# A change to a kernel

A Trainium2 kernel in raw Bass. Each change is traced through the code before it is run; then its result is given, and at the end why.

## The inputs

From the reference program:

~~~python
D_MODEL = 1024
BATCH = 1
SEQ = 1024
DEPTH = 1
DEC_BATCH = 8
DEC_SEQ = 8
PAST_LEN = 256
PAGE_SIZE = 128
D_MIX = D_MODEL
D_CONV = D_MIX // 2
CONV_W = 3
N_HEADS = 8
HEAD_DIM = (D_MIX - D_CONV) // N_HEADS
N_IDX_HEADS = 8
IDX_DIM = 64
TOPK_MAX = 256
Q_BLOCK = 128
ROPE_THETA = 10000.0
N_MEM = 256
MEM_HEADS = 4
MEM_HEAD_DIM = D_MODEL // MEM_HEADS
D_FF = 2816
EPS = 1e-6
ATTN_SCALE = HEAD_DIM ** -0.5
MEM_SCALE = MEM_HEAD_DIM ** -0.5
IDX_SCALE = (N_IDX_HEADS * IDX_DIM) ** -0.5
PROJ_SIZES = (D_CONV, D_CONV, D_CONV, N_HEADS * HEAD_DIM, N_HEADS * HEAD_DIM, N_HEADS * HEAD_DIM, N_IDX_HEADS * IDX_DIM, IDX_DIM, N_IDX_HEADS)
D_IN = 3 * D_CONV + 3 * N_HEADS * HEAD_DIM + N_IDX_HEADS * IDX_DIM + IDX_DIM + N_IDX_HEADS
kernel_name = 'hybrid_conv_dsa_memory_convffn_step'
~~~

The reference program's inputs, by name, type and shape:

~~~text
x_prompt: float32 [1, 1024, 1024]
x_sample: float32 [8, 8, 1024]
cache_k: float32 [1, 20, 128, 8, 64]
cache_v: float32 [1, 20, 128, 8, 64]
cache_idx_k: float32 [1, 20, 128, 64]
state_conv_mix: float32 [1, 8, 2, 512]
state_conv_ffn: float32 [1, 8, 2, 2816]
cache_mem_k: float32 [1, 8, 256, 4, 256]
cache_mem_v: float32 [1, 8, 256, 4, 256]
page_table: int32 [8, 2]
mem_prompt: float32 [1, 256, 1024]
g_mix: float32 [1, 1024]
w_in: float32 [1, 1024, 3656]
conv_mix_w: float32 [1, 3, 512]
q_norm_g: float32 [1, 64]
k_norm_g: float32 [1, 64]
w_out: float32 [1, 1024, 1024]
g_mem: float32 [1, 1024]
g_mem_src: float32 [1, 1024]
w_q_mem: float32 [1, 1024, 1024]
w_kv_mem: float32 [1, 1024, 2048]
mq_norm_g: float32 [1, 256]
mk_norm_g: float32 [1, 256]
w_o_mem: float32 [1, 1024, 1024]
g_ffn: float32 [1, 1024]
w_gu: float32 [1, 1024, 5632]
conv_ffn_w: float32 [1, 3, 2816]
conv_ffn_b: float32 [1, 2816]
w_down: float32 [1, 2816, 1024]
~~~

## The kernel

This version passes the check below. Parts that the changes do not touch are left out, as marked.

~~~python
from contextlib import ExitStack
import math
import numpy as np
import concourse.bass as bass
from concourse import mybir
F32 = mybir.dt.float32
# ... lines 7 to 12 stand in the diff
P = 128
D = 1024
KT = D // P
SEQ = 1024
DEC_B, DEC_T = 8, 8
NS = DEC_B * DEC_T
T = SEQ + NS
NT = 9
NB = SEQ // P
# ... lines 22 to 24 left out
H, HD = 8, 64
DA = H * HD
DC = 512
NC_T = DC // P
D_IN = 3656
MH, MD = 4, 256
# ... lines 31 to 33 left out
TOPK = 256
S_KEYS = PAST + DEC_T
TOPK_S = S_KEYS // 4
EPS = 1e-6
ATT_SCALE = HD ** -0.5
# ... lines 39 to 53 stand in the diff
def token_chunks():
    return [(0, 512), (512, 512), (1024, NS)]
def x_group(j):
    return j if j < 3 else 2 + j // 3
def topk_cols(i):
    return sum((k + 1) * P for k in range(2, i))
def build(nc, io):
    ctx = ExitStack()
    with ctx:
        sems = {}
        on = {}
# ... lines 65 to 81 left out
        def sem(name):
            name = on.get(name, (name, 0))[0]
            if name not in sems:
                sems[name] = ctx.enter_context(nc.semaphore(name))
            return sems[name]
# ... lines 87 to 95 left out
        gb = sb("gb", [P, D], F32)
# ... lines 97 to 105 left out
        pts = sb("pts", [1, DEC_B * NPG], I32)
        m8 = sb("m8", [P, 8], F32)
        sizes = [("XA", 2 * KT * T * 2), ("H", NT * D * 4), ("QK", 2 * KT * T * 2), ("QI", 4 * T * 4),
                 ("KI", T * 4), ("CT", 2 * NC_T * T * 2), ("W", 49152), ("SP", 4416)]
        off, at = {}, 0
        for name, size in sizes:
            off[name] = at
# ... lines 113 to 119 stand in the diff
            if dt != F32:
                v = v.bitcast(dt)
            if len(shape) == 2:
                v = v.rearrange("p (a b) -> p a b", a=shape[0])
            if len(shape) == 3:
                v = v.rearrange("p (a b c) -> p a b c", a=shape[0], b=shape[1])
            return v
        PS = ctx.enter_context(nc.psum_tensor("PS", [P, 8, 512], F32))
        xa_hi, xa_lo = view("XA", 0, [KT, T], F16), view("XA", KT * T * 2, [KT, T], BF16)
        xb_hi, xb_lo = view("QK", 0, [KT, T], F16), view("QK", KT * T * 2, [KT, T], BF16)
        ct_hi, ct_lo = view("CT", 0, [NC_T, T], F16), view("CT", NC_T * T * 2, [NC_T, T], BF16)
        h = view("H", 0, [NT, D])
        v_hi, v_lo = view("H", 0, [NT, DA], F16), view("H", NT * DA * 2, [NT, DA], BF16)
        v_f32 = gb[:, :].rearrange("p (a b) -> p a b", a=2)
        work = view("H", NT * DA * 4, [4224])
        work_s = view("H", NT * DA * 4 + 4224 * 4, [S_KEYS + 8], parts=NS)
        q_hi, q_lo = view("QK", 0, [4, SEQ], F16), view("QK", 8192, [4, SEQ], BF16)
        k_hi, k_lo = view("QK", 16384, [4, SEQ], F16), view("QK", 24576, [4, SEQ], BF16)
        qT_s, kT_s = view("QK", 32768, [4, NS]), view("QK", 33792, [4, NS])
        qi2 = view("QI", 0, [H, SEQ], F16)
        qiT_s = view("QI", H * SEQ * 2, [4, NS])
        ki_hi, ki_lo = view("KI", 0, [SEQ], F16), view("KI", SEQ * 2, [SEQ], F16)
        kiT_s = view("KI", SEQ * 4, [NS])
# ... lines 143 to 146 left out
        squares = view("KI", 0, [512])
        relu = view("CT", 0, [2, SEQ])
# ... lines 149 to 151 left out
        sum_h = view("H", 8448 + 2048, [DEC_B, NS], parts=NS)
        w_relu = view("H", 8448 + 4096, [2, S_KEYS], parts=NS)
        w_sel = view("H", 8448 + 4096 + 2112, [NS], parts=NS)
        w_ht = view("H", 8448 + 4096 + 2112 + 256, [DEC_B], parts=NS)
        c_tt = view("H", 8448 + 4096 + 2112 + 288, [NS], parts=NS)
        c_bb = view("H", 8448 + 4096 + 2112 + 544, [DEC_B], parts=NS)
# ... lines 158 to 161 left out
        tap2 = view("SP", 0, [CW])
        u_state = view("H", NT * DA * 4 + 4224 * 4 + 1088, [NC_T, 18])
        att_sum = view("H", NT * DA * 4 + 4224 * 4 + 1088 + 288, [2, 2, H])
        logit = view("QI", 0, [3, SEQ])
        pT_hi = view("QI", 12288, [2, NB, P], F16)
        pT_lo = view("QI", 16384, [2, NB, P], BF16)
        att_n = gb[:, 0:512]
        kpage = view("SP", 0, [2, DA])
        vpage = gb[:, :].rearrange("p (a b) -> p a b", a=2)
        q_ht = view("QI", 0, [4, DEC_B, NS])
        sel = view("QI", 8192, [DEC_B, NS], parts=NS)
        p_s = view("QI", 10240, [2, S_KEYS], parts=NS)
        pT_s = view("QI", 12352, [2, 3 * NS])
        v_new = view("QI", 13888, [2, DA], parts=DEC_T)
        kTb = view("XA", KT * T * 2 + NC_T * T * 2, [2, 4 * S_KEYS])
        xm_hi, xm_lo = view("QI", 8192, [KT, NMEM], F16), view("QI", 12288, [KT, NMEM], BF16)
        g_src = view("SP", 0, [D])
        memx = view("QI", 0, [2, D])
# ... lines 180 to 182 left out
        mv0 = view("XA", NC_T * T * 2, [2, D])
        mkT = view("QI", 0, [KT, NMEM])
        mv = view("QI", 8192, [2, D])
# ... lines 186 to 189 left out
        mlog = view("CT", 0, [2, D])
# ... lines 191 to 198 left out
        mp_s = view("W", 48128, [NMEM], parts=NS)
        st_mix = view("QK", 0, [DC], parts=20)
        st_ffn = view("QK", 2048, [DFF], parts=20)
        ffn_hi = view("H", 0, [FT, T], F16)
# ... lines 203 to 207 left out
        fw_hi = view("H", fbase + 4448 * 3 + 8192, [2, 2, KT * P], F16)
# ... lines 209 to 211 left out
        dw_hi = view("XA", 0, [2, FT * 256], F16)
# ... lines 213 to 216 left out
        w_hi = [view("W", 16384 + 8192 * k, [KT, 512], F16) for k in range(2)]
# ... lines 218 to 220 left out
        class Weights:
# ... lines 222 to 227 left out
            def load(self, e, n):
                src, width = self.chunks[n]
                for half in range(2):
                    if n >= 1:
                        e.wait_ge(sem(self.n("lo")), upto(self.n("lo"), 2 * (n - 1) + half + 1))
                    parts = src if isinstance(src, list) else [src]
                    c = 0
                    for k, part in enumerate(parts):
# ... lines 236 to 252 left out
            def split_lo(self, e, n, halves=(0, 1)):
                src, width = self.chunks[n]
                for half in halves:
                    e.wait_ge(sem(self.n("hi")), upto(self.n("hi"), 2 * n + half + 1))
                    e.tensor_tensor(w_lo[n % 2][:, 4 * half:4 * half + 4, 0:width], wst[half][:, :, 0:width],
                                    w_hi[n % 2][:, 4 * half:4 * half + 4, 0:width],
                                    ALU.subtract).then_inc(self.s("lo"), 1)
# ... lines 260 to 265 left out
        A = Weights("wa", [(w_in[:, QIB:QIB + 512], 512), (w_in[:, KIB:D_IN], D_IN - KIB)]
                    + [([w_in[:, g * DC + f * P:g * DC + (f + 1) * P] for g in range(3)], 3 * P)
# ... lines 268 to 276 left out
        class Norm:
            def __init__(self, name, tiles, src, hi, lo, ready, junk=None, gain=None):
                self.junk = junk
                self.gain = gb if gain is None else gain
# ... lines 281 to 287 left out
            def act_root(self, e, j):
# ... lines 289 to 291 left out
                if self.junk is None:
# ... lines 293 to 295 left out
                else:
                    out = self.junk[0:n, :]
                e.activation(out, self.src(j), ACT.Square,
                             accum_out=stat[0:n, j:j + 1]).then_inc(self.s("ss"), 1)
                e.wait_ge(sem(self.n("ss")), upto(self.n("ss"), j + 1))
                e.activation(stat[0:n, 16 + j:17 + j], stat[0:n, j:j + 1], ACT.Sqrt, bias=eps[0:n, :],
                             scale=1.0 / D).then_inc(self.s("rt"), 1)
            def dve_norm(self, e, j, out):
# ... lines 304 to 307 left out
                e.scalar_tensor_tensor(out(j), self.src(j), stat[0:n, 32 + j:33 + j], self.gain[0:n, :],
                                       ALU.mult, ALU.mult).then_inc(self.s("xn"), 1)
            def pe_turn(self, e, j, out):
# ... lines 311 to 313 left out
                if self.junk is not None and j >= 2:
# ... lines 315 to 319 left out
            def parts(self, j):
# ... lines 321 to 324 left out
            def act_hi(self, e, j):
                e.wait_ge(sem(self.n("tp")), upto(self.n("tp"), j + 1))
                t, hi, lo = self.parts(j)
                e.activation(hi, t, ACT.Copy).then_inc(self.s("hi"), 1)
            def dve_lo(self, e, j):
                e.wait_ge(sem(self.n("hi")), upto(self.n("hi"), j + 1))
                t, hi, lo = self.parts(j)
                e.tensor_tensor(lo, t, hi, ALU.subtract).then_inc(self.s("lo"), 1)
        tiles = [rows(j) for j in range(NT)]
        N1 = Norm("n1", tiles, lambda j: h[0:rows(j), j, :], xa_hi, xa_lo,
                  lambda e, j: e.wait_ge(sem(f"x_ld{x_group(j)}"), 16 if j < 3 else 48),
                  view("QK", 13312, [D]))
# ... lines 337 to 342 left out
        def dram_rows(pair, j):
            return pair[0][j * P:(j + 1) * P, :] if j < NB else pair[1]
        ITEMS = [(c, j) for c in (A_QI, A_KI, A_Q, A_K) for j in range(NT)]
        NI = len(ITEMS)
        NI1 = 2 * NT
        STORED = [k for k, (c, j) in enumerate(ITEMS) if c in (A_KI, A_K)]
# ... lines 349 to 351 left out
            return len([m for m in STORED if m % 3 == k % 3 and m < k])
        def split_items(L):
            return len([k for k in range(L) if ITEMS[k][1] < NB])
        DOTS = [(i, hh) for i in range(2, NB) for hh in range(H)]
# ... lines 356 to 361 stand in the diff
            return 2 * (m % 2) + ((m // 2) % 2 if ATT[m][0] < 4 else 0)
        UNITS, units_of, out_unit = [], {}, {}
        for m in range(NA + 4):
            if 2 <= m < NA + 2:
# ... lines 366 to 370 left out
            if m >= 4 and ATT[m - 4][1] == H - 1:
                out_unit[ATT[m - 4][0]] = len(UNITS)
                UNITS.append(("out", ATT[m - 4][0]))
        B_KV, B_OUT, B_Q = 0, 4, 6
# ... lines 375 to 385 stand in the diff
        def down_store(e, c):
            for j in range(NT):
                n = c * NT + j
                e.wait_ge(sem("down_ev"), n + 1)
                dstv = io["o_yp"][0, j * P:(j + 1) * P, c * 256:(c + 1) * 256] if j < NB else ys[:, c * 256:(c + 1) * 256]
                e.dma_start(dstv, outb[0:rows(j), n % 4, :]).then_inc(sem(f"y_st{n % 4}"), 16)
        @block.sync
        def _(e):
# ... lines 394 to 398 left out
            for j in range(NT):
                e.dma_start(h[0:rows(j), j, :], dram_rows([io["x_prompt"][0], xs], j)).then_inc(sem(f"x_ld{x_group(j)}"), 16)
                if j == 0:
                    first(gb[:, :], io["g_mix"].broadcast_to([P, D]))
# ... lines 403 to 443 left out
            for n, page in enumerate(pages):
# ... lines 445 to 481 left out
            e.wait_ge(sem("s2_tp"), NI)
# ... lines 483 to 487 left out
            e.wait_ge(sem("mixst_ev"), 1)
            e.dma_start(io["o_cmp"][0, 0], mixst[16:18, :]).then_inc(sem("st_out"), 16)
            e.dma_start(io["o_cms"][0].rearrange("b t d -> (b t) d"), mixst[0:16, :]).then_inc(sem("st_out"), 16)
# ... lines 491 to 493 left out
            for b in range(1, DEC_B):
# ... lines 495 to 497 left out
                if b == DEC_B - 1:
                    e.wait_ge(sem("kb_tp"), DEC_B * NPG)
                    e.dma_start(g_src[:, :], io["g_mem_src"].broadcast_to([P, D])).then_inc(sem("g_ld"), 16)
                    e.wait_ge(sem("sa_qk"), DEC_B)
                    for j in range(2):
                        e.dma_start(memx[:, j, :], io["mem_prompt"][0, j * P:(j + 1) * P, :]).then_inc(sem("memx_ld"), 16)
# ... lines 504 to 524 left out
            e.dma_start(gb[:, :], io["g_mem"].broadcast_to([P, D])).then_inc(sem("g_ld"), 16)
# ... lines 526 to 530 left out
            for s in range(NB + 2):
# ... lines 532 to 538 left out
                if s == 0:
                    e.wait_ge(sem("q7_mm"), upto("q7_mm", 2 * NT))
                    e.wait_ge(sem("n2_xn"), upto("n2_xn", NT))
                    e.dma_start(gb[:, :], io["g_ffn"].broadcast_to([P, D])).then_inc(sem("g_ld"), 16)
# ... lines 543 to 584 left out
            e.dma_start(io["o_cfp"][0, 0], ffnst[16:18, :]).then_inc(sem("st_out"), 16)
            e.dma_start(io["o_cfs"][0].rearrange("b t d -> (b t) d"), ffnst[0:16, :]).then_inc(sem("st_out"), 16)
            e.wait_ge(sem("st_out"), 64)
# ... lines 588 to 622 left out
        def _(e):
# ... lines 624 to 721 left out
            e.wait_ge(sem("s4_ev"), len(L4))
            project_items(NI1, NI)
            e.wait_ge(sem("s2_raw"), NI)
            e.wait_ge(sem("s2_te"), NI)
            e.wait_ge(sem("s2_lo"), split_items(NI))
# ... lines 727 to 729 left out
            t.then_inc(sem("mixst_tp"), 1)
# ... lines 731 to 739 left out
            def sample_scores(b):
# ... lines 741 to 749 left out
                mm.then_inc(sem("sa_qk"), 1)
# ... lines 751 to 773 left out
            e.wait_ge(sem("topk"), 1)
# ... lines 775 to 784 left out
            e.wait_ge(sem("mixst_ev"), 1)
# ... lines 786 to 989 left out
            e.wait_ge(sem("ma_lo"), upto("ma_lo", NB))
# ... lines 991 to 1004 left out
            for f in range(FT):
                for g in range(2):
# ... lines 1007 to 1010 left out
                    for t, (t0, tn) in enumerate(token_chunks()):
# ... lines 1012 to 1045 left out
        def _(e):
            def copy(out, in_, name, **kw):
                e.activation(out, in_, ACT.Copy, **kw).then_inc(sem(name), 1)
            e.wait_ge(sem("eps"), 1)
            A.split_hi(e, 0)
            def project_items(first, end):
                for step in range(first, end + 5):
# ... lines 1053 to 1057 left out
                    if first <= L < end:
# ... lines 1059 to 1063 left out
                        if L >= NI1:
                            e.activation(raws[1][0:n, L % 3, 0:w], PS[0:n, L % 2, 0:w], ACT.Copy)
                            for hh in range(H):
                                d = slice(hh * HD, (hh + 1) * HD)
                                c0 = 48 + H * (L % 2) + hh
                                x = e.activation(squares[0:n, d], PS[0:n, L % 2, d], ACT.Square,
                                                 accum_out=stat[0:n, c0:c0 + 1])
# ... lines 1071 to 1075 left out
                            e.activation(stat[0:n, 64 + c0:72 + c0], stat[0:n, 48 + c0:56 + c0], ACT.Sqrt,
                                         bias=eps[0:n, :], scale=1.0 / HD).then_inc(sem("s2_rt"), 1)
# ... lines 1078 to 1082 left out
                    if first <= q < end:
# ... lines 1084 to 1087 left out
                        if c in (A_Q, A_K) and j == NB:
# ... lines 1089 to 1091 left out
                        elif j == NB:
# ... lines 1093 to 1104 left out
                if m >= 2:
                    e.wait_ge(sem("s3_acc"), m - 1)
                n = (DOTS[m][0] + 1) * P
                e.activation(relu[:, m % 2, 0:n], PS[:, 2 * (m % 2):2 * (m % 2) + 2, :]
                             .rearrange("p a b -> p (a b)")[:, 0:n], ACT.Relu).then_inc(sem("s3_relu"), 1)
# ... lines 1110 to 1116 stand in the diff
                    e.wait_ge(sem("s4_mm"), x + 1)
                    if j >= 2:
                        e.wait_ge(sem(f"v_st{j % 2}"), 16 * (j // 2))
                        e.wait_ge(sem("v_lo"), j - 1)
                    copy(v_f32[0:n, j % 2, :], PS[0:n, x % 8, :], "v_f32")
# ... lines 1122 to 1134 left out
                if t == 2 and g == 2:
                    e.wait_ge(sem("conv_u"), f + 1)
                    for tap, out in enumerate((cc_s, ch_s, tap2)):
                        copy(out[:, 0:CW], u_s[:, tap:tap + CW], "conv_t", scale=mix_sw[:, f, 16 + tap:17 + tap])
# ... lines 1139 to 1144 stand in the diff
            copy(mixst[:, :], PS[0:18, 7, :], "mixst_ev")
            def sample_keys(b):
                for pg in range(NPG):
                    e.wait_ge(sem("kb_tp"), 2 * b + pg + 1)
                    if pg == 0 and b >= 2:
                        e.wait_ge(sem("sa_qk"), b - 1)
                    copy(kTb[:, b % 2, :].rearrange("p (a b) -> p a b", b=S_KEYS)[:, :, pg * PAGE:(pg + 1) * PAGE],
                         PS[:, 2 + pg, :].rearrange("p (a b) -> p a b", b=P), "kb_ev")
            for b in range(DEC_B + 1):
# ... lines 1154 to 1159 left out
                if b < DEC_B:
# ... lines 1161 to 1163 left out
                    e.activation(p_s[:, b % 2, :], PS[0:NS, b % 2, 0:S_KEYS], ACT.Exp, bias=sat_st[:, 1, b:b + 1],
                                 scale=ATT_SCALE, accum_out=sat_st[:, 2, b:b + 1]).then_inc(sem("sa_exp"), 1)
                if b >= 1:
                    q = b - 1
                    e.wait_ge(sem("sa_tt"), q + 1)
                    if q >= 2:
# ... lines 1170 to 1175 stand in the diff
            for j in range(2):
                NM.act_root(e, j)
            for j in range(2):
                NM.act_hi(e, j)
            for it in range(8):
                c, j = it // 2, it % 2
                e.wait_ge(sem("mkv_mm"), it + 1)
                if c < 2:
                    copy(mraw[:, it, :], PS[:, it % 4, :], "mkv_ev")
                    e.wait_ge(sem("mk_ss"), upto("mk_ss", it + 1))
                    e.activation(stat[:, 72:74], stat[:, 64:66], ACT.Sqrt, bias=eps[:, :],
                                 scale=1.0 / MD).then_inc(sem("mk_rt"), 1)
# ... lines 1188 to 1199 left out
            for m in range(NA + 4):
# ... lines 1201 to 1216 left out
                if m < NA:
# ... lines 1218 to 1220 left out
                    e.activation(logit[:, m % 3, 0:n], logit[:, m % 3, 0:n], ACT.Exp, bias=att_st[:, m % 3, 1:2],
                                 scale=ATT_SCALE, accum_out=att_sum[:, i % 2, 0, hh:hh + 1]).then_inc(sem("at_exp"), 1)
# ... lines 1223 to 1233 left out
            for L in range(len(L6) + 2):
# ... lines 1235 to 1246 left out
                if L < len(L6):
                    e.wait_ge(sem("q7_ss"), upto("q7_ss", L + 1))
                    e.activation(stat[0:n, 72:74], stat[0:n, 64:66], ACT.Sqrt, bias=eps[0:n, :],
                                 scale=1.0 / MD).then_inc(sem("q7_rt"), 1)
# ... lines 1251 to 1257 left out
            for j in range(NB + 2):
                hh = j // 2 - 1
                if j % 2 == 0 and j >= 2:
# ... lines 1261 to 1263 left out
                    e.activation(mp_s[:, :], PS[0:NS, 7, 0:NMEM], ACT.Exp, bias=sat_st[:, 1, hh:hh + 1],
                                 scale=MEM_SCALE, accum_out=sat_st[:, 2, hh:hh + 1]).then_inc(sem("ms_exp"), 1)
                if j < NB:
# ... lines 1267 to 1269 left out
                if j < NB:
# ... lines 1271 to 1273 left out
                    for hh in range(MH):
                        x = e.activation(mlog[:, j % 2, hh * NMEM:(hh + 1) * NMEM],
                                         PS[:, hh // 2, (hh % 2) * NMEM:(hh % 2 + 1) * NMEM], ACT.Exp,
                                         bias=mat_st[:, j % 2, 1, hh:hh + 1], scale=MEM_SCALE,
                                         accum_out=mat_st[:, j % 2, 2, hh:hh + 1])
                    x.then_inc(sem("ma_exp"), 1)
                if 1 <= j <= NB:
# ... lines 1281 to 1286 left out
                if j % 2 == 1 and j >= 3:
                    hh = (j - 3) // 2
                    e.wait_ge(sem("mvb_used"), (hh + 1) * DEC_B)
                    copy(xb_hi[:, 2 * hh:2 * hh + 2, SEQ:T],
# ... lines 1291 to 1331 left out
            for f in range(FT):
# ... lines 1333 to 1343 left out
                e.activation(conv_s[:, f % 2, 0:CW], conv_s[:, f % 2, 0:CW], ACT.Silu,
                             bias=ffn_sw[:, f, 19:20]).then_inc(sem("f_silu"), 1)
# ... lines 1346 to 1362 left out
        def _(e):
            cnt = [0]
            def link(ins):
                chain(e, ins, "dve", cnt)
            e.memset(eps[:, :], EPS).then_inc(sem("eps"), 1)
            e.wait_ge(sem("first"), 16 * FIRSTS)
            def head_norm(L, n, v, heads, width, gain, tmp, s_ss, s_rt, last):
                vh = v.rearrange("p (a d) -> p a d", d=width)
                link(e.tensor_tensor(tmp[0:n, :], v, v, ALU.mult))
                e.tensor_reduce(stat[0:n, 64:64 + heads], tmp[0:n, :].rearrange("p (a d) -> p a d", d=width), AX.X,
                                ALU.add).then_inc(sem(s_ss), 1)
                e.wait_ge(sem(s_rt), upto(s_rt, L + 1))
                link(e.reciprocal(stat[0:n, 80:80 + heads], stat[0:n, 72:72 + heads]))
                link(e.tensor_tensor(vh, vh, stat[0:n, 80:80 + heads][:, :, None].broadcast_to([n, heads, width]),
                                     ALU.mult))
                e.tensor_tensor(vh, vh, gain[:, None, :].broadcast_to([n, heads, width]), ALU.mult
                                ).then_inc(sem(last), 1)
            def project_item(L):
# ... lines 1381 to 1384 left out
                if L >= NI1:
# ... lines 1386 to 1388 left out
                    link(e.reciprocal(stat[0:n, 80:80 + H], stat[0:n, c0:c0 + H]))
                    link(e.tensor_tensor(vh, vh, stat[0:n, 80:80 + H][:, :, None].broadcast_to([n, H, HD]),
                                         ALU.mult))
                    e.tensor_tensor(vh, vh, qkg[0:n, int(c == A_K), :][:, None, :].broadcast_to([n, H, HD]), ALU.mult
# ... lines 1393 to 1401 left out
                e.tensor_tensor(rope1[0:n, 0:w].rearrange("p (a d) -> p a d", d=32), r, cs, ALU.mult)
                e.scalar_tensor_tensor(t2[:, :, 0, :], rr[:, :, 1, :], -1.0, sn, ALU.mult, ALU.mult)
                link(e.tensor_tensor(t2[:, :, 1, :], rr[:, :, 0, :], sn, ALU.mult))
# ... lines 1405 to 1408 left out
                if c == A_KI:
                    link(e.tensor_scalar(iwt[0:n, j, :], raw[0:n, L % 3, HD:HD + H], IDX_SCALE, None, ALU.mult))
                    link(e.tensor_tensor(roped[0:n, L % 3, HD:2 * HD], rope1[0:n, 0:w], rope2[0:n, 0:w], ALU.add))
                e.tensor_tensor(roped[0:n, L % 3, 0:w], rope1[0:n, 0:w], rope2[0:n, 0:w], ALU.add
                                ).then_inc(sem("s2_roped"), 1)
                e.wait_ge(sem("s2_roped"), L + 1)
            def item_lo(L):
                c, j = ITEMS[L]
                if j == NB:
# ... lines 1418 to 1420 left out
                if c in (A_Q, A_K):
                    hi, lo = {A_Q: (q_hi, q_lo), A_K: (k_hi, k_lo)}[c]
                    e.tensor_tensor(lo[:, :, tcols(j)], bank, hi[:, :, tcols(j)], ALU.subtract
                                    ).then_inc(sem("s2_lo"), 1)
                elif c == A_KI:
                    e.tensor_tensor(ki_lo[:, tcols(j)], bank[:, 0, :], ki_hi[:, tcols(j)], ALU.subtract
                                    ).then_inc(sem("s2_lo"), 1)
                else:
                    for odd in range(2):
                        x = e.tensor_tensor(other_half(odd)[:, :, tcols(j)], bank[HD * odd:HD * (odd + 1)],
                                            own_half(odd)[:, :, tcols(j)], ALU.subtract)
# ... lines 1432 to 1443 left out
            e.tensor_tensor(w_sel[:, :].rearrange("p (a b) -> p a b", b=DEC_T),
                            c_tt[:, :].rearrange("p (a b) -> p a b", b=DEC_T),
                            iwt[0:NS, NB, :][:, :, None].broadcast_to([NS, H, DEC_T]), ALU.mult
                            ).then_inc(sem("w_sel"), 1)
            for m in range(ND):
# ... lines 1449 to 1451 left out
                out = work[:, topk_cols(i):topk_cols(i) + n]
                src, w = relu[:, m % 2, 0:n], iwt[:, i, hh:hh + 1]
                if hh == 0:
                    x = e.tensor_scalar(out, src, w, None, ALU.mult)
                else:
                    x = e.scalar_tensor_tensor(out, src, w, out, ALU.mult, ALU.add)
                x.then_inc(sem("s3_acc"), 1)
                e.wait_ge(sem("s3_acc"), m + 1)
                if hh == H - 1:
                    d = work[:, topk_cols(i) + i * P:topk_cols(i) + n]
                    link(e.tensor_tensor(d, d, mask01[:, P:2 * P], ALU.add))
            e.wait_ge(sem("w_mm"), 1)
            link(e.tensor_copy(w_ht[:, :], PS[0:NS, 0, 0:DEC_B]))
            for b in range(DEC_B):
# ... lines 1466 to 1468 left out
                e.tensor_scalar(w_relu[:, b % 2, :], PS[0:NS, 1 + b % 2, 0:S_KEYS], 0.0, w_ht[:, b:b + 1],
                                ALU.max, ALU.mult).then_inc(sem("w_relu"), 1)
# ... lines 1471 to 1473 left out
            e.tensor_tensor(work_s[:, PAST:S_KEYS], PS[0:NS, 3, PAST:S_KEYS], smask[0:NS, :], ALU.add
                            ).then_inc(sem("ws_ev"), 1)
            e.wait_ge(sem("ws_ev"), 1)
            def take(v, n, left):
                link(e.max(m8[0:n, :], v))
                if left < 8:
                    link(e.memset(m8[0:n, left:8], NEG))
                link(e.match_replace(v, m8[0:n, :], v, NEG))
            def marked(v):
                e.tensor_scalar(v, v, NEG, MASKED, ALU.not_equal, ALU.mult).then_inc(sem("topk"), 1)
# ... lines 1484 to 1513 stand in the diff
                                ).then_inc(sem("sa_nm"), 1)
                e.wait_ge(sem("sa_exp"), b + 1)
# ... lines 1516 to 1522 stand in the diff
            turn(ROUNDS_TOKENS)
            e.wait_ge(sem("g_ld"), 16)
            for j in range(2):
                NM.dve_norm(e, j, lambda j: memx[:, j, :])
            for j in range(2):
                NM.dve_lo(e, j)
            turn(ROUNDS_KEYS)
            for it in range(4):
                e.wait_ge(sem("mkv_ev"), it + 1)
                head_norm(it, P, mraw[:, it, :], 2, MD, mqkg[:, 1, :], mtmp, "mk_ss", "mk_rt", "mk_out")
                turn(ROUNDS_MEMORY)
            turn(ROUNDS_VALUES)
            e.wait_ge(sem("st_out"), 32)
            e.wait_ge(sem("mk_st"), 64)
            e.wait_ge(sem("mk_te"), 4)
            e.wait_ge(sem("mkv_ev"), 8)
            for m in range(NA + 4):
                if m < NA:
                    i, hh = ATT[m]
                    n = (i + 1) * P
# ... lines 1543 to 1549 stand in the diff
                        e.wait_ge(sem("at_tt"), units_of[m - 3][-1] + 1)
                    e.tensor_tensor_reduce(logit[:, m % 3, 0:n],
                                           PS[:, score_bank(m):score_bank(m) + 2, :].rearrange("p a b -> p (a b)")[:, 0:n],
                                           mask, 1.0, NEG, ALU.add, ALU.max,
                                           att_st[:, m % 3, 0:1]).then_inc(sem("at_max"), 1)
                    e.wait_ge(sem("at_max"), m + 1)
                    e.tensor_scalar(att_st[:, m % 3, 1:2], att_st[:, m % 3, 0:1], -ATT_SCALE, None, ALU.mult
                                    ).then_inc(sem("at_nm"), 1)
                if m >= 4 and ATT[m - 4][1] == H - 1:
                    i = ATT[m - 4][0]
                    link(e.reciprocal(att_sum[:, i % 2, 1, :], att_sum[:, i % 2, 0, :]))
# ... lines 1561 to 1563 left out
                    e.tensor_tensor(att_n.rearrange("p (a b) -> p a b", b=HD),
                                    PS[:, 7, :].rearrange("p (a b) -> p a b", b=HD),
                                    att_sum[:, i % 2, 1, :][:, :, None].broadcast_to([P, H, HD]), ALU.mult
                                    ).then_inc(sem("at_n"), 1)
                if 2 <= m < NA + 2:
                    q = m - 2
                    for u in units_of[q]:
                        _, c0, c1 = UNITS[u]
                        e.wait_ge(sem("at_uhi"), u + 1)
                        e.tensor_tensor(pT_lo[:, q % 2, c0:c1, :].rearrange("p a b -> p (a b)"),
                                        PS[:, 4 + u % 3, 0:(c1 - c0) * P],
                                        pT_hi[:, q % 2, c0:c1, :].rearrange("p a b -> p (a b)"), ALU.subtract
                                        ).then_inc(sem("at_ulo"), 1)
                if m >= 4 and ATT[m - 4][1] == H - 1:
# ... lines 1578 to 1580 left out
                    e.tensor_tensor(xa_lo[:, 0:4, tcols(i)], PS[:, 4 + u % 3, :].rearrange("p (a b) -> p a b", b=P),
                                    xa_hi[:, 0:4, tcols(i)], ALU.subtract).then_inc(sem("at_ulo"), 1)
                turn(ROUNDS_ATT)
            def residual(name, norm, normed, first_ready, gsem):
                for L in range(len(L6) + 2):
                    if L < len(L6):
# ... lines 1587 to 1591 left out
                        e.tensor_tensor(v, PS[0:n, L % 4, :], v, ALU.add).then_inc(sem(f"{name}_ev"), 1)
# ... lines 1593 to 1604 left out
            for j in range(NB + 2):
                hh = j // 2 - 1
                if j % 2 == 0 and j >= 2:
                    e.wait_ge(sem("ms_qk"), hh + 1)
                    link(e.tensor_reduce(sat_st[:, 0, hh:hh + 1], PS[0:NS, 7, 0:NMEM], AX.X, ALU.max))
                    e.tensor_scalar(sat_st[:, 1, hh:hh + 1], sat_st[:, 0, hh:hh + 1], -MEM_SCALE, None, ALU.mult
                                    ).then_inc(sem("ms_nm"), 1)
                if j < NB:
                    e.wait_ge(sem("ma_qk"), upto("ma_qk", j + 1))
                    link(e.tensor_reduce(mat_st[:, j % 2, 0, :],
                                         PS[:, 0:2, :].rearrange("p a (b c) -> p (a b) c", b=2), AX.X, ALU.max))
                    e.tensor_scalar(mat_st[:, j % 2, 1, :], mat_st[:, j % 2, 0, :], -MEM_SCALE, None, ALU.mult
                                    ).then_inc(sem("ma_nm"), 1)
                if j % 2 == 0 and j >= 2:
                    e.wait_ge(sem("ms_exp"), hh + 1)
                    link(e.reciprocal(sat_st[:, 3, hh:hh + 1], sat_st[:, 2, hh:hh + 1]))
                    e.tensor_scalar(mp_s[:, :], mp_s[:, :], sat_st[:, 3, hh:hh + 1], None, ALU.mult
                                    ).then_inc(sem("ms_p"), 1)
                if j < NB:
                    e.wait_ge(sem("ma_exp"), upto("ma_exp", j + 1))
                    link(e.reciprocal(mat_st[:, j % 2, 3, :], mat_st[:, j % 2, 2, :]))
                    v = mlog[:, j % 2, :].rearrange("p (a b) -> p a b", b=NMEM)
                    e.tensor_tensor(v, v, mat_st[:, j % 2, 3, :][:, :, None].broadcast_to([P, MH, NMEM]), ALU.mult
                                    ).then_inc(sem("ma_p"), 1)
                if j % 2 == 1 and j >= 3:
                    hh = (j - 3) // 2
                    e.wait_ge(sem("sm_hi"), hh + 1)
                    e.tensor_tensor(xb_lo[:, 2 * hh:2 * hh + 2, SEQ:T],
                                    PS[:, 7, 384:512].rearrange("p (a b) -> p a b", b=NS),
                                    xb_hi[:, 2 * hh:2 * hh + 2, SEQ:T], ALU.subtract).then_inc(sem("sm_lo"), 1)
                if j >= 2:
                    q = j - 2
                    e.wait_ge(sem("ma_hi"), upto("ma_hi", q + 1))
                    e.tensor_tensor(xb_lo[:, :, tcols(q)], PS[:, 4:6, :].rearrange("p a (c q) -> p (a c) q", q=P),
                                    xb_hi[:, :, tcols(q)], ALU.subtract).then_inc(sem("ma_lo"), 1)
            residual("l8", N3, xnorm, lambda L, j: None, 48)
            for f in range(FT):
# ... lines 1642 to 1646 left out
                link(e.tensor_scalar(cv, gate_s[:, 0:CW], ffn_sw[:, f, 16:17], None, ALU.mult))
                link(e.scalar_tensor_tensor(cv, gate_s[:, 1:1 + CW], ffn_sw[:, f, 17:18], cv, ALU.mult, ALU.add))
                e.scalar_tensor_tensor(cv, gate_s[:, 2:2 + CW], ffn_sw[:, f, 18:19], cv, ALU.mult, ALU.add
# ... lines 1650 to 1652 left out
                v = conv_s[:, f % 2, 0:SEQ]
                e.tensor_tensor(v, PS[:, 3:5, :].rearrange("p a b -> p (a b)"), v, ALU.mult)
                v = conv_s[:, f % 2, SB0:SB0 + DEC_B * STR].rearrange("p (b c) -> p b c", c=STR)[:, :, 0:DEC_T]
                e.tensor_tensor(v, PS[:, 5, 0:NS].rearrange("p (b c) -> p b c", c=DEC_T), v, ALU.mult
                                ).then_inc(sem("f_mul"), 1)
            down_lo(e, 0)
            for n in range(4 * NT):
# ... lines 1660 to 1664 left out
                e.tensor_tensor(outb[0:r, n % 4, :], PS[0:r, 6 + n % 2, 0:256], res[0:r, n % 4, :], ALU.add
                                ).then_inc(sem("down_ev"), 1)
        @block.gpsimd
        def _(e):
# ... lines 1669 to 1682 left out
            def link(ins):
                chain(e, ins, "pool", cnt)
# ... lines 1685 to 1690 left out
            for f in range(NC_T):
# ... lines 1692 to 1699 left out
                e.tensor_copy(u_state[:, f, 16:18], u_s[:, SEQ:SEQ + 2]).then_inc(sem("conv_u"), 1)
# ... lines 1701 to 1704 left out
                e.tensor_tensor(sample(ch_s), spaced(cc_s), sample(cb_s), ALU.mult).then_inc(sem("conv_y"), 1)
                e.wait_ge(sem("conv_hi"), f + 1)
                e.tensor_tensor(ct_lo[:, f, :], ch_s[:, 0:T], ct_hi[:, f, :], ALU.subtract).then_inc(sem("conv_lo"), 1)
# ... lines 1708 to 1737 left out
            e.wait_ge(sem("s2_te"), NI)
# ... lines 1739 to 1744 left out
            for b in range(DEC_B):
                if b >= 2:
                    e.wait_ge(sem("sa_qk"), b - 1)
# ... lines 1748 to 1773 left out
            def gu_lo(n):
                f, g = n // 2, n % 2
                e.wait_ge(sem("fw_hi"), n + 1)
                e.tensor_tensor(fw_lo[:, f % 2, g, :], fst[:, g, :, :].rearrange("p a b -> p (a b)"),
                                fw_hi[:, f % 2, g, :], ALU.subtract).then_inc(sem("fw_lo"), 1)
# ... lines 1779 to 1783 left out
            for f in range(FT):
# ... lines 1785 to 1793 left out
                e.tensor_copy(g_state[:, f, 16:18], gate_s[:, SEQ:SEQ + 2]).then_inc(sem("f_st"), 1)
# ... lines 1795 to 1852 left out
~~~

## The check

Each version is built for the chip and then run in the instruction-level simulator with its race detector on. The run must end, and the outputs must be finite and agree with the reference within bounds. A version can fail by a data race, a semaphore race, a deadlock, NaN or inf, wrong values, a read of memory that it has not written, or a refusal by the build. The simulator fills memory that was never written with NaN and refuses most reads of bytes that still belong to an earlier tile.

## Change 1, to the kernel above

~~~diff
--- before.py
+++ after.py
@@ -7,6 +7,7 @@
 F16 = mybir.dt.float16
 BF16 = mybir.dt.bfloat16
 I32 = mybir.dt.int32
+I8 = mybir.dt.int8
 ALU = mybir.AluOpType
 ACT = mybir.ActivationFunctionType
 AX = mybir.AxisListType
@@ -39,15 +40,18 @@
 MEM_SCALE = MD ** -0.5
 IDX_SCALE = (H * HD) ** -0.5
 NEG = -3.0e38
+TINY = 2.0 ** -126
 MASKED = -1.0e30
 GW = SEQ + 2 + DEC_B * (DEC_T + 2)
 CW = GW - 2
 SB0 = SEQ + 2
 STR = DEC_T + 2
 DIAG = NS + DEC_T
-ROUNDS_BEFORE, ROUNDS_ITEM, ROUNDS_SAMPLE0, ROUNDS_SAMPLE, ROUNDS_TOKENS, ROUNDS_KEYS, ROUNDS_MEMORY, \
-    ROUNDS_VALUES, ROUNDS_ATT = \
-    116, (1, 2), 7, 3, 1, 3, 1, 13, 1
+RADIX = (5, 6, 7)
+NR = len(RADIX)
+BITS = 32
+ROUNDS_CONV, ROUNDS_VALUE, ROUNDS_ITEM, ROUNDS_SAMPLE, ROUNDS_TOKENS, ROUNDS_KEYS, ROUNDS_MEMORY, \
+    ROUNDS_VALUES, ROUNDS_ATT = 4, 2, 1, 1, 1, 2, 3, 3, 1
 QB, KB, VB, QIB, KIB = 1536, 2048, 2560, 3072, 3584
 def rows(j):
     return P if j < NB else NS
@@ -113,7 +117,7 @@
             at += size
         arena = sb("arena", [P, at // 4], F32)
         def view(region, shift, shape, dt=F32, parts=P):
-            size = {F32: 4, F16: 2, BF16: 2}[dt]
+            size = {F32: 4, I32: 4, F16: 2, BF16: 2, I8: 1}[dt]
             n = int(np.prod(shape))
             a = (off[region] + shift) // 4
             v = arena[0:parts, a:a + n * size // 4]
@@ -356,6 +360,9 @@
         ND = len(DOTS)
         L4 = [("c", f, t, g) for f in range(NC_T) for t in range(3) for g in range(3)] + [("v", j) for j in range(NT)]
         N4C = NC_T * 9
+        def has_step(x):
+            return L4[x][0] == "v" or (L4[x][2] < 2 and L4[x][3] != 1)
+        STEPS_L4 = len([x for x in range(len(L4)) if has_step(x)])
         ATT = [(i, hh) for i in range(NB) for hh in range(H)]
         NA = len(ATT)
         def score_bank(m):
@@ -375,11 +382,21 @@
         L6 = [(c, j) for c in range(2) for j in range(NT)]
         N2 = Norm("n2", tiles, lambda j: h[0:rows(j), j, :], xb_hi, xb_lo, None)
         N3 = Norm("n3", tiles, lambda j: h[0:rows(j), j, :], xa_hi, xa_lo, None)
+        junk = view("KI", 2304, [D], BF16)
         NM = Norm("nm", [P, P], lambda j: memx[:, j, :], xm_hi, xm_lo,
-                  lambda e, j: e.wait_ge(sem("memx_ld"), 32), junk=view("KI", 1024, [D], BF16), gain=g_src)
+                  lambda e, j: e.wait_ge(sem("memx_ld"), 32), junk=junk, gain=g_src)
+        def radix_state(k, dt=F32, n=NR):
+            return view("KI", 2048 + 16 * k, [n], dt)
+        rx_sum, rx_goal, rx_pos, rx_sign, rx_cand = (radix_state(k) for k in range(5))
+        rx_cand_i, rx_base, rx_bit, rx_pos_i, rx_neg_i = (radix_state(k, I32) for k in (4, 5, 6, 7, 2))
+        rx_low, rx_high, rx_tmp, rx_over_low, rx_over_high, rx_v, rx_rest = (radix_state(8 + k) for k in range(7))
+        rx_low_i, rx_high_i = radix_state(8, I32), radix_state(9, I32)
+        rx_junk = [view("KI", shift, [(i + 1) * P], I8) for i, shift in zip(RADIX, (3328, 0, 2304))]
+        tie = view("SP", 0, [SEQ], F16)
+        tie_rank = view("SP", 2 * SEQ, [SEQ], F16)
         xnorm = view("QI", 0, [2, D])
         xnorm2 = view("XA", KT * T * 2 + NC_T * T * 2, [2, D])
-        mixst = view("KI", 1024, [DC], parts=18)
+        mixst = view("KI", 0, [DC], parts=18)
         ffnst = view("H", fbase, [DFF], parts=18)
         h3 = nc.dram_tensor("h3_scratch", [T, D], F32, kind="Internal").ap()
         FIRSTS, CONSTS = 4, 13
@@ -1110,7 +1127,21 @@
             e.wait_ge(sem("ik_tp"), 1)
             copy(kiTb[:, :, 0:PAST], PS[:, 4:8, :].rearrange("p a (b c) -> p (a b) c", c=PAST), "ik_ev")
             copy(kiTb[:, :, PAST:S_KEYS], kiT_s[:, :].rearrange("p (b c) -> p b c", c=DEC_T), "ik_ev")
+            steps = [0]
+            def sign_step():
+                if steps[0] == BITS:
+                    return
+                e.wait_ge(sem("rx_cand"), steps[0] + 1)
+                for a, i in enumerate(RADIX):
+                    n = (i + 1) * P
+                    kw = dict(bias=rx_cand[:, a:a + 1], scale=rx_sign[:, a:a + 1]) if steps[0] else {}
+                    x = e.activation(rx_junk[a][:, 0:n], work[:, topk_cols(i):topk_cols(i) + n], ACT.Sign,
+                                     accum_out=rx_sum[:, a:a + 1], **kw)
+                x.then_inc(sem("rx_sum"), 1)
+                steps[0] += 1
             for x, item in enumerate(L4):
+                if x >= 1 and has_step(x - 1):
+                    sign_step()
                 if item[0] == "v":
                     j = item[1]
                     n = rows(j)
@@ -1139,6 +1170,8 @@
                     e.wait_ge(sem("conv_y"), f + 1)
                     e.wait_ge(sem("s3_acc"), ND)
                     copy(ct_hi[:, f, :], ch_s[:, 0:T], "conv_hi")
+            sign_step()
+            e.wait_ge(sem("rx_sum"), steps[0])
             e.wait_ge(sem("conv_lo"), NC_T)
             project_items(NI1, NI)
             e.wait_ge(sem("mixst_tp"), 1)
@@ -1170,6 +1203,9 @@
                         e.wait_ge(sem("sv_used"), q - 1)
                     copy(pT_s[:, q % 2, 0:2 * NS], PS[:, 4, 0:2 * NS], "sa_pte")
                     copy(pT_s[0:DEC_T, q % 2, 2 * NS:3 * NS], PS[0:DEC_T, 4, 2 * NS:3 * NS], "sa_pte")
+                if b == 0:
+                    e.wait_ge(sem("st_out"), 32)
+                sign_step()
             e.wait_ge(sem("sv_used"), DEC_B)
             copy(xa_hi[:, 0:4, SEQ:T], PS[:, 5, 0:4 * NS].rearrange("p (a b) -> p a b", b=NS), "sa_hi")
             e.wait_ge(sem("st_out"), 32)
@@ -1484,30 +1520,99 @@
             for left in range(TOPK_S, 0, -8):
                 take(work_s[:, :], NS, left)
             marked(work_s[:, :])
+            for a, i in enumerate(RADIX):
+                x = e.memset(rx_goal[:, a:a + 1], float(2 * TOPK - 1 - (i + 1) * P))
+            x.then_inc(sem("rx_cand"), 1)
+            def radix_step(k):
+                bit = BITS - 1 - k
+                if k >= 1:
+                    flip = (1 << bit) | (1 << bit - 1 if bit else 0)
+                    link(e.tensor_scalar(rx_base[:, :], rx_cand_i[:, :], flip, None, ALU.bitwise_xor))
+                e.wait_ge(sem("rx_sum"), k + 1)
+                if k == 0:
+                    link(e.tensor_tensor(rx_pos[:, :], rx_sum[:, :], rx_goal[:, :], ALU.is_ge))
+                    link(e.tensor_scalar(rx_sign[:, :], rx_pos[:, :], 2.0, -1.0, ALU.mult, ALU.add))
+                    link(e.tensor_scalar(rx_tmp[:, :], rx_goal[:, :], 2.0, -1.0, ALU.mult, ALU.add))
+                    link(e.tensor_tensor(rx_tmp[:, :], rx_tmp[:, :], rx_pos[:, :], ALU.mult))
+                    link(e.tensor_scalar(rx_goal[:, :], rx_goal[:, :], -1.0, 1.0, ALU.mult, ALU.add))
+                    link(e.tensor_tensor(rx_goal[:, :], rx_goal[:, :], rx_tmp[:, :], ALU.add))
+                    e.memset(rx_cand[:, :], -2.0).then_inc(sem("rx_cand"), 1)
+                    e.wait_ge(sem("rx_cand"), 2)
+                    return
+                link(e.tensor_tensor(rx_bit[:, :], rx_sum[:, :], rx_goal[:, :], ALU.is_ge))
+                e.scalar_tensor_tensor(rx_cand_i[:, :], rx_bit[:, :], bit, rx_base[:, :], ALU.logical_shift_left,
+                                       ALU.bitwise_or).then_inc(sem("rx_cand"), 1)
+                e.wait_ge(sem("rx_cand"), k + 2)
             def selection():
-                for i in range(2, NB):
+                for i in range(2, RADIX[0]):
                     v = work[:, topk_cols(i):topk_cols(i) + (i + 1) * P]
                     for left in range(TOPK, 0, -8):
                         take(v, P, left)
-                        taken[0] += 1
+                        done[0] += 1
                         if left <= 8:
                             marked(v)
                         yield
-            taken = [0]
+                e.wait_ge(sem("rx_cand"), BITS + 1)
+                e.wait_ge(sem("sa_qk"), DEC_B)
+                link(e.tensor_copy(rx_pos_i[:, :], rx_pos[:, :]))
+                link(e.tensor_scalar(rx_neg_i[:, :], rx_pos_i[:, :], 1, None, ALU.bitwise_xor))
+                link(e.tensor_scalar(rx_cand_i[:, :], rx_cand_i[:, :], 0x7fffffff, None, ALU.bitwise_and))
+                link(e.tensor_tensor(rx_low_i[:, :], rx_cand_i[:, :], rx_neg_i[:, :], ALU.add))
+                link(e.tensor_tensor(rx_high_i[:, :], rx_cand_i[:, :], rx_pos_i[:, :], ALU.add))
+                for v in (rx_low, rx_high):
+                    link(e.tensor_scalar(rx_tmp[:, :], v[:, :], TINY, None, ALU.is_ge))
+                    link(e.tensor_tensor(rx_tmp[:, :], rx_tmp[:, :], rx_sign[:, :], ALU.mult))
+                    link(e.tensor_tensor(v[:, :], v[:, :], rx_tmp[:, :], ALU.mult))
+                yield
+                for a, i in enumerate(RADIX):
+                    n = (i + 1) * P
+                    x = work[:, topk_cols(i):topk_cols(i) + n]
+                    one = slice(a, a + 1)
+                    for v, over in ((rx_low, rx_over_low), (rx_high, rx_over_high)):
+                        link(e.tensor_scalar(tie[:, 0:n], x, v[:, one], None, ALU.is_gt, ALU.add,
+                                             accum_out=over[:, one]))
+                    link(e.tensor_scalar(rx_tmp[:, one], rx_over_low[:, one], float(TOPK), None, ALU.is_ge))
+                    link(e.tensor_tensor(rx_v[:, one], rx_high[:, one], rx_low[:, one], ALU.subtract))
+                    link(e.scalar_tensor_tensor(rx_v[:, one], rx_v[:, one], rx_tmp[:, one], rx_low[:, one], ALU.mult,
+                                                ALU.add))
+                    link(e.tensor_tensor(rx_rest[:, one], rx_over_low[:, one], rx_over_high[:, one], ALU.subtract))
+                    link(e.scalar_tensor_tensor(rx_rest[:, one], rx_rest[:, one], rx_tmp[:, one], rx_over_low[:, one],
+                                                ALU.mult, ALU.subtract))
+                    link(e.tensor_scalar(rx_rest[:, one], rx_rest[:, one], float(TOPK), None, ALU.add))
+                    yield
+                    link(e.tensor_scalar(tie[:, 0:n], x, rx_v[:, one], None, ALU.is_equal))
+                    link(e.tensor_tensor_scan(tie_rank[:, 0:n], tie[:, 0:n], tie[:, 0:n], 0.0, ALU.add, ALU.max))
+                    yield
+                    link(e.scalar_tensor_tensor(tie[:, 0:n], tie_rank[:, 0:n], rx_rest[:, one], tie[:, 0:n], ALU.is_le,
+                                                ALU.mult))
+                    link(e.scalar_tensor_tensor(tie[:, 0:n], x, rx_v[:, one], tie[:, 0:n], ALU.is_gt, ALU.add))
+                    done[0] += TOPK // 8
+                    e.tensor_scalar(x, tie[:, 0:n], -MASKED, MASKED, ALU.mult, ALU.add).then_inc(sem("topk"), 1)
+                    yield
+            done = [0]
             rounds = selection()
             def turn(n):
                 for _ in range(n):
                     next(rounds, None)
-            turn(ROUNDS_BEFORE)
+            updates = [0]
+            def update():
+                if updates[0] < BITS:
+                    radix_step(updates[0])
+                    updates[0] += 1
+            for x in range(len(L4)):
+                if has_step(x):
+                    update()
+                    turn(ROUNDS_VALUE if L4[x][0] == "v" else ROUNDS_CONV)
             for L in range(NI1, NI + 2):
                 if L < NI:
                     project_item(L)
                 if L >= NI1 + 2:
                     item_lo(L - 2)
-                if L < NI:
-                    turn(ROUNDS_ITEM[L % 2])
-            turn(ROUNDS_SAMPLE0)
+                if L < NI and done[0] < 3 * TOPK // 8:
+                    turn(ROUNDS_ITEM)
             for b in range(DEC_B):
+                if b >= 1:
+                    update()
                 e.wait_ge(sem("sa_qk"), b + 1)
                 link(e.tensor_reduce(sat_st[:, 0, b:b + 1], PS[0:NS, b % 2, 0:S_KEYS], AX.X, ALU.max))
                 e.tensor_scalar(sat_st[:, 1, b:b + 1], sat_st[:, 0, b:b + 1], -ATT_SCALE, None, ALU.mult
@@ -1516,7 +1621,10 @@
                 link(e.reciprocal(sat_st[:, 3, b:b + 1], sat_st[:, 2, b:b + 1]))
                 e.tensor_scalar(p_s[:, b % 2, :], p_s[:, b % 2, :], sat_st[:, 3, b:b + 1], None, ALU.mult
                                 ).then_inc(sem("sa_p"), 1)
-                turn(ROUNDS_SAMPLE)
+                if done[0] < 3 * TOPK // 8:
+                    turn(ROUNDS_SAMPLE)
+            while updates[0] < BITS:
+                update()
             e.wait_ge(sem("sa_hi"), 1)
             e.tensor_tensor(xa_lo[:, 0:4, SEQ:T], PS[:, 5, 0:4 * NS].rearrange("p (a b) -> p a b", b=NS),
                             xa_hi[:, 0:4, SEQ:T], ALU.subtract).then_inc(sem("sa_lo"), 1)
@@ -1543,7 +1651,8 @@
                     mask = mask01[:, P:2 * P] if i == 0 else mask01[:, :] if i == 1 else \
                         work[:, topk_cols(i):topk_cols(i) + n]
                     if i >= 2 and hh == 0:
-                        turn(max(0, TOPK // 8 * (i - 1) - taken[0]))
+                        while done[0] < TOPK // 8 * (i - 1):
+                            turn(1)
                         e.wait_ge(sem("topk"), i)
                     e.wait_ge(sem("at_qk"), m // 2 + 1)
                     if m >= 3:
~~~

### Trace

1. Hunks in order.
- Constants: adds `I8`, `TINY`, `RADIX = (5, 6, 7)`, `BITS = 32` and new `ROUNDS_*` counts.
- `view`: I32 and I8 sizes.
- `has_step` and `STEPS_L4`: which L4 items carry a radix step.
- KI layout: `junk` at 2304, radix states at 2048+16k, `rx_junk`, `mixst` at 0. SP layout: `tie` and `tie_rank`.
- Scalar queue: `sign_step` reads `work`, writes `rx_junk` and `rx_sum`; semaphores `rx_cand` and `rx_sum`. It also gains a wait on `st_out` at b == 0.
- Vector queue: `radix_step`, new `selection`, new turn counts, `update`, and a `done` loop before attention.

2. KI bytes. The region has T*4 = 4352 bytes. States reach 2048+16*14+12 = 2284. `rx_junk` for i=5 is 3328..4096, for i=6 is 0..896, for i=7 is 2304..3328. `junk` is 2304..4352, and `mixst` and `squares` are 0..2048. The states collide with none of the live scratch. `ki_hi` and `ki_lo` die before the first `rx_cand`, since all ND scores are accumulated by then. `kiT_s` at 4096 is copied to `kiTb` before the steps; only `junk` covers it, much later.

3. Does `rx_junk[1]` overwrite `mixst` during its store? The last L4 step precedes `copy(mixst...)`, with `e.wait_ge(sem("rx_sum"), steps[0])` before `project_items`. The next one is at the end of b=0, behind `e.wait_ge(sem("st_out"), 32)`. The two mixst DMAs supply exactly 32, after `mixst_ev`, which the scalar queue has already issued. Closed.

4. Step counts. Each conv f has t=0,1 and g=0,2: four steps, 16 in all; nine value items make 25. The scalar queue calls `sign_step` at x with `has_step(x-1)`, plus once after the loop for x=44: 25. Its b loop adds b=0..6: 32, and then returns early. The vector queue makes 25 updates, then b=1..7: 32. The `while` adds none.

5. Handshake. The first memset group gives `rx_cand` 1. Scalar step 0 waits 1 and gives `rx_sum` 1. Update 0 waits 1 and gives 2. A middle case, update 25 at b=1, waits `rx_sum` 26, which is raised at the scalar end of b=0; that step waits `rx_cand` 26, given by update 24. Update 31 gives 33, which `BITS + 1` needs. No cycle in the printed queues. The tensor-engine order of the sample index scores against L4 is left out, so nothing is concluded from it.

6. Data sharing in a step. placeholder The new candidate is written after `rx_sum` k+1, so after those reads. `rx_sum` is rewritten only after the next `rx_cand`, which follows the linked compare. `work` rounds meanwhile touch i=2..4 while Sign reads i=5..7. No race here.

7. Turns. Conv 16*4 = 64 and values 9*2 = 18 make 82; 14 item turns bring `done` to 96 and the guard stops them. The sample guard gives none. `ROUNDS_TOKENS` = 1 performs only the conversion block. Does `tie` overwrite `g_src`? The first `tie` write is in `turn(ROUNDS_KEYS)`, after both `NM.dve_norm` reads and `dve_lo`. Page buffer `kpage` is dead after `kb_tp`. The nine remaining yields fit in 2+12, so `done` = 192 before attention, and `topk` reaches 7 for i=7. Closed on the printed lines.

8. Radix arithmetic. Goal for i=5 is 511-768 = -257; step 0 compares the sum of signs. For a positive result `rx_goal` stays g; for a negative one it becomes 1-g. The candidate -2.0 is 0xC0000000. At k=1, bit=30, flip = 0x60000000: bit 30 is cleared and 29 set, then 30 is restored when the count passes. k=31 uses flip = 1. These are xor, shift and or, exact in raw-bit mode. The affine of Sign is one fused rounding, so signs are right. The search ends at the exact 32-bit pattern.

9. Conversion to a threshold. `rx_pos` (slot 2) is copied to `rx_pos_i` (slot 7) before `rx_neg_i` reuses slot 2; fine. Then come
`link(e.tensor_tensor(rx_low_i[:, :], rx_cand_i[:, :], rx_neg_i[:, :], ALU.add))`
and the same for `rx_high_i`. Is an int32 add of a float's bit pattern exact on this engine? A threshold near 1.0 has pattern 0x3f800000, about 1.07e9. The Trainium skill's Vector engine page says compute is fp32 internally and integer operands are converted, exact only below 2^24. The exact wrapping integer add it describes belongs to GPSIMD. If that holds for this add, the operand is rounded to a 24-bit significand: a multiple of 64 at 1.07e9. The +1 would then vanish, and `rx_low` would equal `rx_high`, up to 32 units from the found pattern.

10. Consequence, positive row without ties, true 256th value p. If the pattern rounds down, both counts are 256, `rx_tmp` = 1, `rx_rest` = 0-256+256 = 0, and x > v selects 256. If it rounds up past p, over is 255, v = low, rest = 1, but `is_equal` against v finds no element. Only 255 keys are kept, and the 256th gets MASKED. On that reading about half of such rows would be affected, for i=5..7. A negative row would behave likewise with the direction reversed. The values stay finite.

11. Size of that error: one of 256 keys missing, at a low index score but with an ordinary attention weight. An attention row averages 256 values, so for uncorrelated values the loss is about 1/16 of its size. The high plus low splits of index and attention operands suggest the kernel works close to fp32 accuracy. The bound itself is not printed.

12. Other operands. `tie` in F16 holds 0 or 1, and `tie_rank` reaches at most 1024, exact in F16. The scan computes (tie + state) max tie, a running count. Its F16 output could meet a low-precision check; the Trainium skill does not say. `accum_out` targets are F32. The last line maps 1 to 0 and 0 to -1e30.

13. Weighing. Synchronisation, aliasing and counts close. The doubt left by the printed lines is the int32 add: if it is computed in fp32, it loses the low bits of the threshold on every schedule and drops the 256th key in about half of the radix rows. The forecast is finite wrong values; what stays open is whether this add is computed in fp32 and whether the bound notices one lost key.

Verdict before the run: it gives wrong values (chance of passing: 45 in 100).

### Result

The version failed with a data race.

~~~text
RaceCondition: Single-core race (core 0)
WRITE(arena) without proper synchronization with prior op WRITE(arena) which is Activation instruction #485, but this WRITE is only synchronized with Activation instructions through #482. The current op is SDMA packets on HWDGE queue of SP (qSPDynamicHW) engines 0,1,2,3,4,5,6,7 (#128 on engine 0).
Prior Instruction I-14992 : ACT Activation wait:S[mixst_tp]>=1 out=[dt.float32@arena_set+30976:[[49808, 18], [1, 512]]] in=[dt.float32@PS_set+3584:[[4096, 18], [1, 512]], 0, 1, 0] func=ActivationFunctionType.Copy  update:S[mixst_ev]++1
Current Instruction I-454 :  SP DMACopy out=[dt.float32@arena_set+30608:[[49808, 8], [1, 512]]] in=[dt.float32@o_vs_set+4096:[[512, 8], [1, 512]]] queue=qSPDynamicHW mode=Copy oob_is_err=True cce_op=AluOpType.bypass single_packet=False ant_dge_precooked=True  update:S[vn_ld1]+=16
~~~

## Trying a fix

The later write, I-454, starts at float 30608, which is QI byte 15936: slot 1 of `v_new`. The slot is 2048 bytes long and QI ends at 17408, so it runs 576 bytes into KI. The earlier write, I-14992, is `copy(mixst[:, :], PS[0:18, 7, :], "mixst_ev")` at float 30976, byte 0 of KI. The load is ordered only through Activation #482; the copy is #485. The line `mixst = view("KI", 0, ...)` set this off; at 1024 they were disjoint. The same slip places `rx_junk[1]` on KI 0..896, written by Sign steps during the sample loop. Both need space outside 0..576 and outside the states at 2048..2284. Moving them keeps the loads early; another wait in the load queue would not protect live values from later Sign steps.

~~~diff
--- before.py
+++ after.py
@@ -392,10 +392,10 @@
         rx_low, rx_high, rx_tmp, rx_over_low, rx_over_high, rx_v, rx_rest = (radix_state(8 + k) for k in range(7))
         rx_low_i, rx_high_i = radix_state(8, I32), radix_state(9, I32)
-        rx_junk = [view("KI", shift, [(i + 1) * P], I8) for i, shift in zip(RADIX, (3328, 0, 2304))]
+        rx_junk = [view("KI", shift, [(i + 1) * P], I8) for i, shift in zip(RADIX, (3328, 1024, 2304))]
         tie = view("SP", 0, [SEQ], F16)
         tie_rank = view("SP", 2 * SEQ, [SEQ], F16)
         xnorm = view("QI", 0, [2, D])
         xnorm2 = view("XA", KT * T * 2 + NC_T * T * 2, [2, D])
-        mixst = view("KI", 0, [DC], parts=18)
+        mixst = view("KI", 2304, [DC], parts=18)
         ffnst = view("H", fbase, [DFF], parts=18)
         h3 = nc.dram_tensor("h3_scratch", [T, D], F32, kind="Internal").ap()
~~~

`mixst` now fills 2304..4352 and `rx_junk[1]` 1024..1920, clear of the 576 bytes and the states. `mixst` shares bytes with the other two junk rows, but `rx_sum` and `st_out` order those uses. It also covers `kiT_s`, whose printed reader, the `kiTb` copy, comes earlier on the same queue, ahead of its wait on `rx_sum`. A left-out reader or view is a small risk. The int32 add in the threshold conversion stays and may show as wrong values, which is the larger risk. Chance of passing: 66 in 100.

The patched version failed with a data race.

~~~text
RaceCondition: Single-core race (core 0)
WRITE(arena) without proper synchronization with prior op READ(arena) which is DVE instruction #665, but this WRITE is only synchronized with DVE instructions through #664.
Prior Instruction I-17830 : DVE TensorScalarPtr wait:S[dve]>=400 out=[dt.float32@arena_set+14848:[[49808, 128], [1, 768]]] in=[dt.float16@arena_set+97408:[[99616, 128], [1, 768]], 1000000000000000000000000000000, -1000000000000000000000000000000] op0=AluOpType.mult reverse0=False op1=AluOpType.add reverse1=False apply_transpose=False is_tensor_scalar_addr=False is_scalar_tensor_tensor=False is_tensor_tensor_scan=False negate_second_output=False  update:S[topk]++1
[cut]
~~~

### A second try, on top of the first

The first cause was right: its race is gone, and one that it hid now shows. I-17830 is the last operation for i=5: it reads 768 F16 values of `tie` at SP byte 0, writes `work` and raises `topk`. The message is cut before the current instruction. `ROUNDS_MEMORY` is 3, so one `turn` runs i=5's third part and then i=6's first, likely the unsynchronised write: `is_gt` into `tie`. Every other write there goes through `link`; this operation raises `topk`, but the Vector queue does not wait on it, so the next write is ordered only through #664. The step from i=6 to i=7 repeats this. The queue must wait for `topk` >= i: one signal for `work_s`, then one per row block from 2. Step 9's int32 additions also need exact halves, if the page's limit holds for them.

~~~diff
--- before.py
+++ after.py
@@ -1558,6 +1558,12 @@
                 link(e.tensor_scalar(rx_neg_i[:, :], rx_pos_i[:, :], 1, None, ALU.bitwise_xor))
                 link(e.tensor_scalar(rx_cand_i[:, :], rx_cand_i[:, :], 0x7fffffff, None, ALU.bitwise_and))
-                link(e.tensor_tensor(rx_low_i[:, :], rx_cand_i[:, :], rx_neg_i[:, :], ALU.add))
-                link(e.tensor_tensor(rx_high_i[:, :], rx_cand_i[:, :], rx_pos_i[:, :], ALU.add))
+                for v, inc in ((rx_low_i, rx_neg_i), (rx_high_i, rx_pos_i)):
+                    link(e.tensor_scalar(rx_bit[:, :], rx_cand_i[:, :], 0xffff, None, ALU.bitwise_and))
+                    link(e.tensor_tensor(rx_bit[:, :], rx_bit[:, :], inc[:, :], ALU.add))
+                    link(e.tensor_scalar(rx_base[:, :], rx_bit[:, :], 0x10000, None, ALU.bitwise_and))
+                    link(e.tensor_scalar(rx_bit[:, :], rx_bit[:, :], 0xffff, None, ALU.bitwise_and))
+                    link(e.tensor_scalar(v[:, :], rx_cand_i[:, :], 0x7fff0000, None, ALU.bitwise_and))
+                    link(e.tensor_tensor(v[:, :], v[:, :], rx_base[:, :], ALU.add))
+                    link(e.tensor_tensor(v[:, :], v[:, :], rx_bit[:, :], ALU.bitwise_or))
                 for v in (rx_low, rx_high):
                     link(e.tensor_scalar(rx_tmp[:, :], v[:, :], TINY, None, ALU.is_ge))
@@ -1589,4 +1595,5 @@
                     done[0] += TOPK // 8
                     e.tensor_scalar(x, tie[:, 0:n], -MASKED, MASKED, ALU.mult, ALU.add).then_inc(sem("topk"), 1)
+                    e.wait_ge(sem("topk"), i)
                     yield
             done = [0]
~~~

The wait needs counts 5, 6 and 7, all raised earlier on the same queue, so it cannot deadlock, and it orders the read of `tie` before its next write. The halved additions stay exact in fp32: at most 65536 in the low part, multiples of 65536 in the high part. `rx_base` and `rx_bit` are dead by then. The risks are a left-out view, such as `mtmp`, sharing SP while `tie` lives across turns, and a further hidden race. Chance of passing: 72 in 100.

The patched version passed the check.

The run confirms that both races are gone with these placements and the `topk` wait; the patched version was not run on a chip. The patch cures them and gives up no part of the change. "Step 9's int32 additions also need exact halves" is not shown. That i=6's first write was the second party, marked likely, was not shown either.

## Why change 1 failed

The rule that decides the first fault comes from the message: two writes to shared bytes need an order, whatever regions the views are named after. Before the change, `mixst` at 1024 began beyond the 576-byte spill, and no Sign step wrote scratch there, so the placement alone protected these lines. A chip could be harmed: either the new V rows or the `o_cms` output could be corrupted, depending on timing (not run). The overlap is on partitions 0 to 7, so rows 16 and 17, which go to `o_cmp`, are outside it.

The second message is cut before its later write, but the wait that removed it points to a write on the Vector queue. On that reading the second fault has its own rule: the check also wants a wait or an explicit drain between a read and a later write of the same bytes on the Vector engine. Raising `topk` is not enough; the queue has to wait for it or drain. The old selection had no `tie` to reuse, and `marked(v)` was followed by work on another row block. Whether a chip would be harmed by this pair is open: the Vector queue is first in, first out, and it was not run.

The trace in hindsight. Step 2 went wrong. Its sentence on the states holds against the scratch that it lists, but it listed only views named "KI" and never asked whether a neighbouring view ran past its own region. QI precedes KI in `sizes`. Adding sizes also shows `pT_lo` ending at QI byte 20480, 3072 bytes into KI and over the states; the selection ends before attention, so they are dead by then.

Step 3 tested `rx_junk[1]` only against `mixst`, although `sign_step()` runs at the end of samples 0 to 6, the span in which slot 1 of `v_new` is in use for samples 1, 3 and 5. That is a second likely corruption (not run; the lines that load and read the slot are left out).

Step 7 followed `tie` against `g_src` and `kpage`, but not from one radix row to the next. Step 13 called synchronisation and aliasing closed on that basis.

Both failures were races, and the patched version splits the additions into exact parts. The passing run therefore does not tell whether the plain int32 add would have failed. The Trainium skill's VectorE page gives integers as exact only below 2^24.

To carry over. When a change moves a buffer to a new offset in a hand-laid arena, compute absolute start and end for every live view in the neighbouring regions too, since a view may run past the region it is named after. When scratch is reused from one round to the next, look for a wait after the last read of each round, not only for a signal.
